# A change to a kernel

A Trainium2 kernel in Tile for eight cores. Each change is traced through the code before it is run; then its result is given, and at the end why.

## The inputs

From the reference program:

~~~python
D_MODEL = 1024
BATCH = 1
SEQ = 512
DEPTH = 1
CHUNK = 64
N_META = 16
HEAD_DIM = 64
N_HEADS = (D_MODEL // 2) // HEAD_DIM
N_KV_HEADS = 2
GQA_RATIO = N_HEADS // N_KV_HEADS
WINDOW = 128
WIN_CHUNKS = WINDOW // CHUNK
D_ATTN = N_HEADS * HEAD_DIM
D_KV = N_KV_HEADS * HEAD_DIM
POOL_WINDOWS = (2, 4, 8, 16)
N_POOL_GROUPS = len(POOL_WINDOWS)
D_POOL = D_MODEL // 2
POOL_GROUP_DIM = D_POOL // N_POOL_GROUPS
D_MIX = D_ATTN + D_POOL
D_IN = D_ATTN + 2 * D_KV + D_POOL
N_EXPERTS = 32
TOP_K = 4
D_EXPERT = D_MODEL
SWIGLU_LIMIT = 7.0
SWIGLU_ALPHA = 1.702
MOE_BLOCK = 256
EPS = 1e-5
NEG = -1e30
kernel_name = "hymba_swa_sink_pool_moe_streaming"
_drawn_inputs = setup_float32
def setup_float32(seed: int = 0) -> dict:
    key = jax.random.key(0)
    ks = jax.random.split(key, 20)
    f32 = jnp.float32
    nrm = lambda k, shape, s: (jax.random.normal(k, shape, f32) * s).astype(f32)
    return {
        "x": nrm(ks[0], (BATCH, SEQ, D_MODEL), 1.0),
        "meta_tokens": nrm(ks[1], (N_META, D_MODEL), 1.0),
        "norm_mix_g": 1.0 + nrm(ks[2], (DEPTH, D_MODEL), 0.02),
        "w_in": nrm(ks[3], (DEPTH, D_MODEL, D_IN), D_MODEL ** -0.5),
        "b_in": nrm(ks[4], (DEPTH, D_IN), 0.02),
        "attn_sinks": nrm(ks[5], (DEPTH, N_HEADS), 0.5),
        "w_pool": nrm(ks[6], (DEPTH, N_POOL_GROUPS, POOL_GROUP_DIM, POOL_GROUP_DIM), POOL_GROUP_DIM ** -0.5),
        "pool_scale": 1.0 + nrm(ks[7], (DEPTH, D_POOL), 0.02),
        "w_out": nrm(ks[8], (DEPTH, D_MIX, D_MODEL), D_MIX ** -0.5),
        "norm_ffn_g": 1.0 + nrm(ks[9], (DEPTH, D_MODEL), 0.02),
        "w_router": nrm(ks[10], (DEPTH, D_MODEL, N_EXPERTS), D_MODEL ** -0.5),
        "b_router": nrm(ks[11], (DEPTH, N_EXPERTS), 0.01),
        "w_gate": nrm(ks[12], (DEPTH, N_EXPERTS, D_MODEL, D_EXPERT), D_MODEL ** -0.5),
        "b_gate": nrm(ks[13], (DEPTH, N_EXPERTS, D_EXPERT), 0.02),
        "w_up": nrm(ks[14], (DEPTH, N_EXPERTS, D_MODEL, D_EXPERT), D_MODEL ** -0.5),
        "b_up": nrm(ks[15], (DEPTH, N_EXPERTS, D_EXPERT), 0.02),
        "w_down": nrm(ks[16], (DEPTH, N_EXPERTS, D_EXPERT, D_MODEL), D_EXPERT ** -0.5),
        "b_down": nrm(ks[17], (DEPTH, N_EXPERTS, D_MODEL), 0.02),
        "norm_final_g": 1.0 + nrm(ks[18], (D_MODEL,), 0.02),
    }
def setup_float32(seed=0):
    import zlib
    import numpy as np
    out = dict(_drawn_inputs(seed))
    spreads = {}
    factors = {'attn_sinks': 6.04, 'b_gate': 7.062, 'b_up': 8.0, 'b_down': 6.756, 'norm_final_g': 2.907}
    for name, (base, spread) in spreads.items():
        noise = np.random.default_rng([zlib.crc32(name.encode()), seed]).standard_normal(out[name].shape)
        drawn = base * np.exp(spread * noise) if base else spread * noise
        out[name] = __import__('jax').numpy.asarray(drawn.astype(out[name].dtype))
    for name, factor in factors.items():
        out[name] = (out[name] * factor).astype(out[name].dtype)
    return out
def setup_inputs():
    return {k: jnp.asarray(v).astype(jnp.bfloat16) for k, v in setup_float32(0).items()}
~~~

## The kernel

This version passes the check below.

~~~python
from concourse import mybir
import concourse.bass as bass
BF = mybir.dt.bfloat16
F32 = mybir.dt.float32
AF = mybir.ActivationFunctionType
OP = mybir.AluOpType
AX = mybir.AxisListType
GROUPS = [list(range(8))]
CAP = 96
NBX = (512 - 1) // CAP
NQ = 4
CH = 256
ENG = mybir.EngineType
NEG = -1.0e30
def input_shard_spec():
    e = ("core_a", "core_b", "hbm")
    s = {}
    for n in ("w_gate", "w_up", "w_down"):
        s[n] = (None, e, None, None)
    for n in ("b_gate", "b_up"):
        s[n] = (None, e, None)
    return s
def kernel(tc, ins, outs):
    nc = tc.nc
    V, S, G, PE = nc.vector, nc.scalar, nc.gpsimd, nc.tensor
    SYNC = mybir.DependencyInfo(mybir.DependencyClass.Sync, mybir.DependencyReason.DATA)
    x, meta = ins["x"], ins["meta_tokens"]
    w_in = ins["w_in"][0].rearrange("(k p) c -> p k c", p=128)
    w_out = ins["w_out"][0].rearrange("(k p) c -> p k c", p=128)
    from contextlib import ExitStack
    es = ExitStack()
    with es:
        cp = es.enter_context(tc.sbuf_pool(name="const", bufs=1))
        wp = es.enter_context(tc.sbuf_pool(name="wring", bufs=18))
        psp = es.enter_context(tc.psum_pool(name="ps", bufs=1))
        rot = [0]
        def ps(p, shape, dt=F32, b=None):
            if b is None:
                b = rot[0] % 8
                rot[0] += 1
            t = psp.tile([128, 512], F32, name="ps", tag=f"b{b}")
            n = 1
            for s_ in shape:
                n *= s_
            v = t[:] if dt == F32 else t[:].bitcast(dt)
            v = v[:p, :n]
            if len(shape) == 2:
                v = v.rearrange("p (a b) -> p a b", a=shape[0])
            elif len(shape) == 3:
                v = v.rearrange("p (a b c) -> p a b c", a=shape[0], b=shape[1])
            return v
        es.enter_context(tc.manual_schedule(engines={
            ENG.PE, ENG.DVE, ENG.Activation, ENG.Pool, ENG.SP}))
        fmsg = cp.tile([64, 1024], BF, name="fmsg")
        gates = cp.tile([64, 32], F32, name="gates")
        evf = cp.tile([128, 4, 1024], BF, name="evf")
        evg = cp.tile([128, 4, 32], F32, name="evg")
        y8 = [cp.tile([64, 8, CH], BF, name=f"y8_{c}") for c in range(4)]
        fin = cp.tile([64, 8, 2, 512], BF, name="fin")
        hres = cp.tile([64, 1024], F32, name="hres")
        gf = cp.tile([64, 1024], BF, name="gf")
        vc2 = cp.tile([128, 76], F32, name="vc2")
        ap_ = tc.sbuf_pool(name="attn", bufs=1)
        ap = ap_.__enter__()
        xo = ap.tile([64, 1024], BF, name="xo")
        xm = ap.tile([80, 1024], BF, name="xm")
        wkv = ap.tile([128, 8, 256], BF, name="wkv")
        wq = ap.tile([128, 8, 512], BF, name="wq")
        wpi = ap.tile([128, 8, 512], BF, name="wpi")
        wo = ap.tile([128, 8, 1024], BF, name="wo")
        vt1 = ap.tile([8, 128], BF, name="vt1")
        vt2 = ap.tile([76, 128], BF, name="vt2")
        brow = ap.tile([1, 768], BF, name="brow")
        mrow = ap.tile([2, 4, 145], BF, name="mrow")
        skt = ap.tile([2, 4], BF, name="skt")
        wpool = ap.tile([128, 4, 128], BF, name="wpool")
        wr = ap.tile([128, 8, 32], BF, name="wr")
        br = ap.tile([64, 32], BF, name="br")
        bd = ap.tile([32, 1024], BF, name="bd")
        stream = []
        def sload(out, in_, eng=None):
            d = (eng or nc.sync).dma_start(out=out, in_=in_)
            if len(stream) >= 4:
                tc.add_manual_dep(d.ins, stream[-4].ins.name, SYNC, reason="queue depth")
            stream.append(d)
            return d
        def sload2(out, in_):
            sload(out[:, 0:4, :], in_[:, 0:4, :])
            sload(out[:, 4:8, :], in_[:, 4:8, :])
        def rows(dst, src):
            nc.sync.dma_start(out=dst, in_=src.rearrange("(k p) -> k p", p=128))
        V.memset(mrow[:], 0.0)
        sload(wq[:, 0:4, 0:256], w_in[:, 0:4, 0:256], nc.scalar)
        sload(wq[:, 4:8, 0:256], w_in[:, 4:8, 0:256], nc.scalar)
        S.dma_start(out=vt1[:], in_=ins["norm_mix_g"][0].rearrange("(k p) -> k p", p=128))
        S.dma_start(out=brow[:], in_=ins["b_in"][:, 0:768])
        pid_s = nc.sync.partition_id()
        nc.sync.dma_start(out=xo[:], in_=x[0, bass.ds(pid_s * 64, 64), :])
        prev = nc.sync.snap(((pid_s + 7) % 8) * 64)
        nc.sync.dma_start(out=xm[16:80, :], in_=x[0, bass.ds(prev, 64), :])
        nc.sync.dma_start(out=xm[0:16, :], in_=meta[:, :])
        sload2(wkv[:], w_in[:, :, 512:768])
        nc.sync.dma_start(out=skt[:], in_=ins["attn_sinks"][0].rearrange("(j h) -> h j", h=2))
        sload2(wq[:, :, 256:512], w_in[:, :, 256:512])
        sload2(wpi[:, :, 0:256], w_in[:, :, 768:1024])
        nc.sync.dma_start(out=wpool[:], in_=ins["w_pool"][0].rearrange("g c e -> c g e"))
        rows(vt2[0:4, :], ins["pool_scale"][0])
        rows(vt2[4:12, :], ins["norm_ffn_g"][0])
        sload2(wpi[:, :, 256:512], w_in[:, :, 1024:1280])
        nc.sync.dma_start(out=vt2[12:44, :], in_=ins["b_gate"][0].rearrange("e (k p) -> (e k) p", p=128))
        nc.sync.dma_start(out=vt2[44:76, :], in_=ins["b_up"][0].rearrange("e (k p) -> (e k) p", p=128))
        sload2(wo[:, :, 0:256], w_out[:, :, 0:256])
        nc.sync.dma_start(out=wr[:], in_=ins["w_router"][0].rearrange("(k p) e -> p k e", p=128))
        sload2(wo[:, :, 256:512], w_out[:, :, 256:512])
        nc.sync.dma_start(out=br[:], in_=ins["b_router"][0:1, :].broadcast_to([64, 32]))
        sload2(wo[:, :, 512:768], w_out[:, :, 512:768])
        nc.sync.dma_start(out=bd[:], in_=ins["b_down"][0])
        sload2(wo[:, :, 768:1024], w_out[:, :, 768:1024])
        nc.sync.dma_start(out=gf[:], in_=ins["norm_final_g"][None, :].broadcast_to([64, 1024]))
        gu = {}
        dn = {}
        wgv = ins["w_gate"][0].rearrange("e (k p) f -> e p k f", p=128)
        wuv = ins["w_up"][0].rearrange("e (k p) f -> e p k f", p=128)
        wdv = ins["w_down"][0].rearrange("e (k p) f -> e p k f", p=128)
        def wtile(src):
            t = wp.tile([128, 8, 256], BF, name="wt", tag="wt")
            sload2(t, src)
            return t
        def load_gu(e, qs):
            for q in qs:
                gu[e, q, 0] = wtile(wgv[e][:, :, q * 256:(q + 1) * 256])
                gu[e, q, 1] = wtile(wuv[e][:, :, q * 256:(q + 1) * 256])
        def load_dn(e):
            for c in range(4):
                dn[c, e] = wtile(wdv[e][:, :, c * CH:(c + 1) * CH])
        load_gu(0, (0, 1, 2, 3))
        load_gu(1, (0,))
        load_dn(0)
        load_gu(1, (1, 2, 3))
        ones = cp.tile([128, 128], BF, name="ones")
        V.memset(ones[:], 1.0)
        ident = cp.tile([128, 128], BF, name="ident")
        G.affine_select(out=ident[:], in_=ones[:], compare_op=OP.is_equal, fill=0.0, base=0,
                        pattern=[[-1, 128]], channel_multiplier=1)
        mhalf = cp.tile([128, 2], F32, name="mhalf")
        V.memset(mhalf[:], -0.5)
        ss = ap.tile([128, 2], F32, name="ss")
        V.memset(ss[:], 1.0)
        ssa = ap.tile([64, 1], F32, name="ssa")
        ssb = ap.tile([80, 1], F32, name="ssb")
        qbd = ap.tile([128, 4, 128], BF, name="qbd")
        V.memset(qbd[:], 0.0)
        ind = ap.tile([2, 128], BF, name="ind")
        G.affine_select(out=ind[:], in_=ones[0:2, :], compare_op=OP.is_ge, fill=0.0, base=0,
                        pattern=[[1, 128]], channel_multiplier=-64)
        G.affine_select(out=ind[:], in_=ind[:], compare_op=OP.is_ge, fill=0.0, base=63,
                        pattern=[[-1, 128]], channel_multiplier=64)
        warm = cp.tile([128, 1], F32, name="warm")
        S.activation(warm[:], mhalf[:, 0:1], AF.Exp)
        upper = cp.tile([128, 128], BF, name="upper")
        G.affine_select(out=upper[:], in_=ones[:], compare_op=OP.is_gt, fill=0.0, base=0,
                        pattern=[[1, 128]], channel_multiplier=-1)
        iota = cp.tile([128, CAP], BF, name="iota")
        G.iota(iota[:], pattern=[[1, CAP]], base=1, channel_multiplier=0,
               allow_small_or_imprecise_dtypes=True)
        identf = cp.tile([128, 128], F32, name="identf")
        G.tensor_copy(identf[:], ident[:])
        mtab = ap.tile([128, 8], F32, name="mtab")
        V.memset(mtab[:], 1.0)
        V.memset(mtab[:, 0:1], 0.0)
        pid_v = nc.vector.partition_id()
        msel = ap.tile([128, 1], F32, name="msel")
        V.tensor_copy(msel[:], mtab[:, bass.ds(pid_v, 1)])
        mneg = ap.tile([128, 1], F32, name="mneg")
        V.tensor_scalar(mneg[:], msel[:], 1.0, -NEG, OP.subtract, OP.mult)
        for j in range(4):
            V.tensor_scalar(mrow[:, j, 80:144], ones[0:2, 0:64], mneg[0:2, :], None, OP.mult)
        cc = es.enter_context(tc.collective(
            replica_groups=GROUPS, sems=10,
            shared_outs=[evf[:], evg[:], fin[:]] + [t[:] for t in y8]))
        uT = ap.tile([128, 8, 144], BF, name="uT")
        def rstd_of(out, s_, n):
            V.tensor_scalar(out, s_, 1.0 / n, 1e-5, OP.mult, OP.add)
            G.tensor_tensor(out, out, mhalf[0:out.shape[0], 0:out.shape[1]], OP.pow)
        wps = ps(128, [128], b=0)
        def spin(n):
            for i in range(n):
                PE.matmul(wps, lhsT=ones[:], rhs=ones[:], start=(i == 0), stop=(i == n - 1))
        def spin_at(n, b):
            t = ps(128, [128], b=b)
            for i in range(n):
                PE.matmul(t, lhsT=ones[:], rhs=ones[:], start=(i == 0), stop=(i == n - 1))
        spin(36)
        gps1 = ps(128, [8], BF, b=1)
        PE.transpose(gps1, vt1[:], ident[0:8, 0:8])
        gmix = ap.tile([128, 8], F32, name="gmix")
        jka = ap.tile([64, 1024], BF, name="jka", tag="hTj")
        jkb = ap.tile([80, 1024], BF, name="jkb", tag="u80")
        S.activation(jka[:], xo[:], AF.Square, accum_out=ssa[:])
        V.scalar_tensor_tensor(jkb[:], xm[:], 1.0, xm[:], OP.mult, OP.mult, accum_out=ssb[:])
        V.tensor_scalar(ss[0:64, 0:1], ssa[:], 1.0 / 1024, 1e-5, OP.mult, OP.add)
        V.tensor_scalar(ss[0:80, 1:2], ssb[:], 1.0 / 1024, 1e-5, OP.mult, OP.add)
        G.tensor_tensor(ss[:], ss[:], mhalf[:], OP.pow)
        V.tensor_copy(gmix[:], gps1)
        brd = ap.tile([1, 2, 2, 64], BF, name="brd")
        V.tensor_copy(brd[:], brow[:, 512:640].rearrange("a (g d) -> a g d", g=2).unsqueeze(2).broadcast_to([1, 2, 2, 64]))
        G.tensor_copy(mrow[:, :, 144], skt[:])
        us = []
        for (xt, n, col) in ((xo, 64, 0), (xm, 80, 1)):
            u = ap.tile([128, 1024], BF, name="u", tag=f"u{n}")
            V.tensor_scalar(u[:n, :], xt[:n, :], ss[:n, col:col + 1], None, OP.mult)
            us.append(u)
        hT = ap.tile([128, 2, 4, 64], F32, name="hT", tag="hTj")
        hps = [ps(128, [4, 64], b=6 + i) for i in range(2)]
        for d in range(8):
            PE.matmul(hps[d // 4][:, d % 4, :], lhsT=xo[:, d * 128:(d + 1) * 128], rhs=ident[0:64, 0:64],
                      start=(d % 4 == 0), stop=False)
        qps = [ps(128, [2, 64], b=2 + i) for i in range(2)]
        kps = ps(128, [2, 144], b=4)
        vpa = ps(80, [2, 128], b=5)
        for t in range(4):
            PE.matmul(qps[t // 2][:, t % 2, :], lhsT=brow[:, t * 128:(t + 1) * 128], rhs=ones[0:1, 0:64],
                      start=(t % 2 == 0), stop=False)
        for i in range(2):
            PE.matmul(vpa[:, i, :], lhsT=ones[0:1, :80], rhs=brow[:, 640:768], start=(i == 0), stop=False)
        for g in range(2):
            PE.matmul(kps[:, g, :], lhsT=brd[:, g, :, :].rearrange("p a b -> p (a b)"),
                      rhs=ones[0:1, 0:1].broadcast_to([1, 144]), start=(g == 0), stop=False)
        spin(14)
        wkd = ap.tile([128, 8, 2, 2, 64], BF, name="wkd")
        for g in range(2):
            G.tensor_copy(wkd[:, :, g, :, :], wkv[:, :, g * 64:g * 64 + 64].unsqueeze(2).broadcast_to([128, 8, 2, 64]))
        for i, (u, n, off) in enumerate(((us[0], 64, 0), (us[1], 80, 64))):
            tp = ps(128, [8, n], BF, b=i)
            for k in range(8):
                PE.transpose(tp[:, k, :], u[:n, k * 128:(k + 1) * 128], ident[:n, :n])
            V.tensor_tensor(uT[:, :, off:off + n], tp, gmix[:].unsqueeze(2).broadcast_to([128, 8, n]), OP.mult)
        for t in range(4):
            for k in range(8):
                PE.matmul(qps[t // 2][:, t % 2, :], lhsT=wq[:, k, t * 128:(t + 1) * 128], rhs=uT[:, k, 0:64],
                          start=False, stop=(k == 7 and t % 2 == 1))
        for g in range(2):
            for k in range(8):
                PE.matmul(kps[:, g, :], lhsT=wkd[:, k, g, :, :].rearrange("p a b -> p (a b)"),
                          rhs=uT[:, k, :], start=False, stop=(k == 7 and g == 1))
        for h in range(2):
            sl = slice(h * 64, h * 64 + 64)
            V.tensor_scalar(qbd[sl, 0:2, sl], qps[0][sl], 0.125, None, OP.mult)
            S.activation(qbd[sl, 2:4, sl], qps[1][sl], AF.Copy, scale=0.125)
        kT = ap.tile([128, 2, 144], BF, name="kT")
        V.tensor_copy(kT[:], kps)
        sps = [ps(128, [2, 145], b=i) for i in range(2)]
        for jj in range(2):
            PE.matmul(sps[jj], lhsT=ind[:], rhs=mrow[:, jj * 2:jj * 2 + 2, :], start=True, stop=False)
        for j in range(4):
            PE.matmul(sps[j // 2][:, j % 2, 0:144], lhsT=qbd[:, j, :], rhs=kT[:, j // 2, :], start=False,
                      stop=(j % 2 == 1))
        nm = ap.tile([128, 4], F32, name="nm")
        den = ap.tile([128, 4], F32, name="den")
        pe_ = ap.tile([128, 4, 145], F32, name="pe_")
        pb = ap.tile([128, 4, 144], BF, name="pb")
        for jj in range(2):
            V.tensor_reduce(nm[:, jj * 2:jj * 2 + 2], sps[jj], AX.X, OP.max, negate=True)
        for j in range(4):
            S.activation(pe_[:, j, :], sps[j // 2][:, j % 2, :], AF.Exp, bias=nm[:, j:j + 1],
                         accum_out=den[:, j:j + 1])
        for i, (n, off) in enumerate(((64, 0), (80, 64))):
            for k in range(8):
                PE.matmul(vpa[0:n, i, :], lhsT=uT[:, k, off:off + n], rhs=wkv[:, k, 128:256], start=False,
                          stop=(k == 7 and i == 1))
        ppss = []
        for gg in range(2):
            pps = ps(128, [2, 144], b=2 + gg)
            for g2 in range(2):
                g = gg * 2 + g2
                for k in range(8):
                    PE.matmul(pps[:, g2, :], lhsT=wpi[:, k, g * 128:(g + 1) * 128], rhs=uT[:, k, :],
                              start=(k == 0 and g2 == 0), stop=(k == 7 and g2 == 1))
            ppss.append(pps)
        vo = ap.tile([64, 2, 2, 64], BF, name="vo")
        vm = ap.tile([80, 2, 2, 64], BF, name="vm")
        pw = ap.tile([128, 4, 80], F32, name="pw")
        pmeta = ap.tile([128, 4, 16], F32, name="pmeta")
        vps2 = ps(128, [76], BF, b=4)
        PE.transpose(vps2, vt2[:], ident[0:76, 0:76])
        tpa = ps(64, [4, 128], BF, b=0)
        tpb = ps(80, [4, 128], BF, b=1)
        def vcopy(eng, vt_, n, i):
            eng(vt_[:], vpa[0:n, i, :].rearrange("p (g d) -> p g d", g=2).unsqueeze(2).broadcast_to([n, 2, 2, 64]))
        vcopy(S.copy, vo, 64, 0)
        vcopy(S.copy, vm, 80, 1)
        for jj in range(2):
            V.reciprocal(den[:, jj * 2:jj * 2 + 2], den[:, jj * 2:jj * 2 + 2])
            for j in (jj * 2, jj * 2 + 1):
                V.tensor_scalar(pb[:, j, :], pe_[:, j, 0:144], den[:, j:j + 1], None, OP.mult)
        for gg in range(2):
            gs = slice(gg * 2, gg * 2 + 2)
            S.copy(pw[:, gs, 16:80], ppss[gg][:, :, 0:64])
            S.copy(pmeta[:, gs, :], ppss[gg][:, :, 64:80])
        def pool_fix(gg):
            gs = slice(gg * 2, gg * 2 + 2)
            V.tensor_tensor(pw[:, gs, 0:16], ppss[gg][:, :, 128:144], pmeta[:, gs, :], OP.subtract)
            V.scalar_tensor_tensor(pw[:, gs, 0:16], pw[:, gs, 0:16], msel[:], pmeta[:, gs, :], OP.mult, OP.add)
        pTa = ap.tile([64, 4, 128], BF, name="pTa")
        pTb = ap.tile([80, 4, 128], BF, name="pTb")
        for j in range(4):
            PE.transpose(tpa[:, j, :], pb[:, j, 0:64], ident[:])
        for j in range(4):
            PE.transpose(tpb[:, j, :], pb[:, j, 64:144], ident[:])
        pool_fix(0)
        V.tensor_copy(pTa[:], tpa)
        S.copy(pTb[:], tpb)
        mixT = ap.tile([128, 8, 64], BF, name="mixT")
        ops_ = [ps(128, [2, 128], b=(5, 0)[i]) for i in range(2)]
        for half, (vv, pT) in enumerate(((vo, pTa), (vm, pTb))):
            for j in range(4):
                g = j // 2
                PE.matmul(ops_[g][:, j % 2, :], lhsT=vv[:, g, :, :].rearrange("p a b -> p (a b)"), rhs=pT[:, j, :],
                          start=(half == 0 and j % 2 == 0), stop=(half == 1 and j % 2 == 1))
        S.copy(vc2[:], vps2)
        pscale = vc2[:, 0:4]
        gffn = vc2[:, 4:12]
        bg = vc2[:, 12:44]
        bu = vc2[:, 44:76]
        pool_fix(1)
        dT = ap.tile([128, 4, 64], BF, name="dT")
        src = pw
        for lvl in range(4):
            w = 2 << lvl
            st = w // 2
            dst = ap.tile([128, 4, 80], F32, name=f"sw{lvl}")
            V.tensor_tensor(dst[:, lvl:4, w - 1:80], src[:, lvl:4, w - 1:80], src[:, lvl:4, w - 1 - st:80 - st], OP.add)
            V.scalar_tensor_tensor(dT[:, lvl, :], dst[:, lvl, 16:80], 1.0 / w, pw[:, lvl, 16:80], OP.mult, OP.subtract)
            src = dst
            if lvl == 0:
                V.tensor_copy(mixT[0:64, 0:2, :], ops_[0][0:64, :, 0:64])
                V.tensor_copy(mixT[64:128, 0:2, :], ops_[0][64:128, :, 64:128])
        S.copy(mixT[0:64, 2:4, :], ops_[1][0:64, :, 0:64])
        S.copy(mixT[64:128, 2:4, :], ops_[1][64:128, :, 64:128])
        def out_proj(ds, ks):
            for d in ds:
                for k in ks:
                    PE.matmul(hps[d // 4][:, d % 4, :], lhsT=wo[:, k, d * 128:(d + 1) * 128], rhs=mixT[:, k, :],
                              start=False, stop=(k == 7 and d % 4 == 3))
        out_proj((0, 1, 2, 3), (0, 1, 2, 3))
        yps = ps(128, [4, 64], b=2)
        for g in range(4):
            PE.matmul(yps[:, g, :], lhsT=wpool[:, g, :], rhs=dT[:, g, :], start=True, stop=True)
        V.tensor_tensor(mixT[:, 4:8, :], yps, pscale.unsqueeze(2).broadcast_to([128, 4, 64]), OP.mult)
        out_proj((4, 5, 6, 7), (0, 1, 2, 3))
        out_proj(range(8), (4, 5, 6, 7))
        wrf = ap.tile([128, 8, 32], F32, name="wrf")
        G.tensor_copy(wrf[:], wr[:])
        sq = ap.tile([128, 2, 4, 64], BF, name="sq")
        hg = ap.tile([128, 2, 4, 64], F32, name="hg")
        hgb = ap.tile([128, 2, 4, 64], BF, name="hgb")
        gfb = lambda i: gffn[:, i * 4:i * 4 + 4].unsqueeze(2).broadcast_to([128, 4, 64])
        V.tensor_tensor(hg[:, 0], hps[0], gfb(0), OP.mult)
        S.activation(sq[:, 1], hps[1], AF.Square)
        S.activation(sq[:, 0], hps[0], AF.Square)
        V.tensor_tensor(hg[:, 1], hps[1], gfb(1), OP.mult)
        V.tensor_copy(hgb[:, 0], hg[:, 0])
        S.copy(hgb[:, 1], hg[:, 1])
        spin_at(6, 5)
        sps1 = ps(64, [8], b=3)
        rps = ps(64, [64], b=0)
        for k in (4, 5, 6, 7, 0, 1, 2, 3):
            PE.matmul(sps1[:, 0:1], lhsT=sq[:, k // 4, k % 4, :], rhs=ones[:, 0:1], start=(k == 4), stop=(k == 3))
        for k in range(8):
            PE.matmul(rps[:, 0:32], lhsT=hg[:, k // 4, k % 4, :], rhs=wrf[:, k, :], start=(k == 0), stop=(k == 7))
        rs = ap.tile([64, 1], F32, name="rs")
        rstd_of(rs[:], sps1[:, 0:1], 1024)
        ftp = [ps(64, [512], BF, b=b) for b in (1, 4)]
        for k in range(8):
            PE.transpose(ftp[k // 4][:, (k % 4) * 128:(k % 4 + 1) * 128], hgb[:, k // 4, k % 4, :], ident[:])
        spin_at(24, 5)
        lg = ap.tile([64, 32], F32, name="lg")
        V.scalar_tensor_tensor(lg[:], rps[:, 0:32], rs[:], br[:], OP.mult, OP.add)
        t8 = ap.tile([64, 8], F32, name="t8")
        V.max(t8[:], lg[:])
        ntop = ap.tile([64, 1], F32, name="ntop")
        V.tensor_scalar(ntop[:], t8[:, 0:1], -1.0, None, OP.mult)
        el = ap.tile([64, 32], F32, name="el")
        S.activation(fmsg[:, 0:512], ftp[0], AF.Copy, scale=rs[:])
        V.tensor_scalar(fmsg[:, 512:1024], ftp[1], rs[:], None, OP.mult)
        S.activation(el[:], lg[:], AF.Exp, bias=ntop[:])
        gden = ap.tile([64, 1], F32, name="gden")
        em = ap.tile([64, 32], F32, name="em")
        V.scalar_tensor_tensor(em[:], lg[:], t8[:, 3:4], el[:], OP.is_ge, OP.mult, accum_out=gden[:])
        V.reciprocal(gden[:], gden[:])
        V.tensor_scalar(gates[:], em[:], gden[:], None, OP.mult)
        inc0 = cc.remote_dma_broadcast_einops(evf[:], fmsg[:], remote_sem=cc.sems[0],
                                              repeat="R (j p) c -> S (R p) j c", sizes={"j": 4})
        inc7 = cc.remote_dma_broadcast_einops(evg[:], gates[:], remote_sem=cc.sems[7],
                                              repeat="R (j p) c -> S (R p) j c", sizes={"j": 4})
        cc.wait_inc(cc.sems[7], inc7, acquire=[evg[:]])
        cc.wait_inc(cc.sems[0], inc0, acquire=[evf[:]])
        V.tensor_copy(hT[:, 0], hps[0])
        S.copy(hT[:, 1], hps[1])
        gT = ap.tile([32, 64], BF, name="gT")
        gtp = ps(32, [64])
        PE.transpose(gtp, gates[:], identf[0:64, 0:64])
        V.tensor_copy(gT[:], gtp)
        for hh in range(2):
            rps2 = ps(64, [512])
            for k in range(4):
                PE.transpose(rps2[:, k * 128:(k + 1) * 128], hT[:, hh, k, :], identf[:])
            S.copy(hres[:, hh * 512:(hh + 1) * 512], rps2)
        for hh in range(2):
            bps = ps(64, [512])
            PE.matmul(bps, lhsT=gT[:], rhs=bd[:, hh * 512:(hh + 1) * 512], start=True, stop=True)
            V.tensor_tensor(hres[:, hh * 512:(hh + 1) * 512], bps, hres[:, hh * 512:(hh + 1) * 512], OP.add)
        load_gu(2, (0,))
        ap_.__exit__(None, None, None)
        mp_ = tc.sbuf_pool(name="moe", bufs=1, reuse_waits="tile")
        mp = es.enter_context(mp_)
        ep = es.enter_context(tc.sbuf_pool(name="act", bufs=2, reuse_waits="tile"))
        gm = mp.tile([128, 4, 4], F32, name="gm")
        V.tensor_copy(gm[:], evg[:, :, bass.ds(pid_v * 4, 4)])
        mk = mp.tile([128, 16], BF, name="mk")
        V.tensor_scalar(mk[:], gm[:].rearrange("p j e -> p (j e)"), 0.0, None, OP.is_gt)
        gmb = mp.tile([128, 16], BF, name="gmb")
        S.activation(gmb[:], gm[:].rearrange("p j e -> p (j e)"), AF.Copy, scale=0.5)
        spin_at(24, 5)
        pps2 = ps(128, [16])
        for j in range(4):
            for i in range(j):
                PE.matmul(pps2[:, j * 4:j * 4 + 4], lhsT=ones[:], rhs=mk[:, i * 4:i * 4 + 4], start=(i == 0), stop=False)
            PE.matmul(pps2[:, j * 4:j * 4 + 4], lhsT=upper[:], rhs=mk[:, j * 4:j * 4 + 4], start=(j == 0), stop=True)
        posp = mp.tile([128, 16], F32, name="posp")
        V.scalar_tensor_tensor(posp[:], pps2, 1.0, mk[:], OP.add, OP.mult)
        pm = mp.tile([128, 4, 4, CAP], BF, name="pm")
        def onehot(e):
            for j in range(4):
                V.tensor_scalar(pm[:, e, j, :], iota[:], posp[:, j * 4 + e:j * 4 + e + 1], None, OP.is_equal)
        hid = mp.tile([128, 4, 8, CAP], BF, name="hid")
        sT = mp.tile([CAP, 4, 512], BF, name="sT")
        gsl = mp.tile([CAP, 4], F32, name="gsl")
        xgs = {}
        def do_gather(xg, pme):
            for hh in range(2):
                gps = ps(128, [4, CAP])
                for k in range(4):
                    for j in range(4):
                        kk = hh * 4 + k
                        PE.matmul(gps[:, k, :], lhsT=evf[:, j, kk * 128:(kk + 1) * 128], rhs=pme[:, j, :],
                                  start=(j == 0), stop=(j == 3))
                if hh == 0:
                    S.copy(xg[:, 0:4, :], gps)
                else:
                    V.tensor_copy(xg[:, 4:8, :], gps)
        def gather(e):
            xgs[e] = ep.tile([128, 8, CAP], BF, name="xg", tag="xg")
            do_gather(xgs[e], pm[:, e])
        def do_gate_up(e, q, xg, wg, wu, hout):
            ups = [ps(128, [2, CAP]) for _ in range(2)]
            for m, w in enumerate((wg, wu)):
                for f in range(2):
                    for k in range(8):
                        PE.matmul(ups[m][:, f, :], lhsT=w[:, k, f * 128:(f + 1) * 128], rhs=xg[:, k, :],
                                  start=(k == 0), stop=(k == 7))
            g1 = ep.tile([128, 2, CAP], BF, name="g1", tag="g1")
            u1 = ep.tile([128, 2, CAP], BF, name="u1", tag="u1")
            th = ep.tile([128, 2, CAP], BF, name="th", tag="th")
            for f in range(2):
                b = e * 8 + q * 2 + f
                V.tensor_scalar(g1[:, f, :], ups[0][:, f, :], bg[:, b:b + 1], 7.0, OP.add, OP.min)
                S.activation(u1[:, f, :], ups[1][:, f, :], AF.Identity, bias=bu[:, b:b + 1])
            S.activation(th[:], g1[:], AF.Tanh, scale=0.851)
            V.tensor_scalar(u1[:], u1[:], 7.0, -7.0, OP.min, OP.max)
            V.scalar_tensor_tensor(g1[:], th[:], 1.0, g1[:], OP.add, OP.mult)
            V.scalar_tensor_tensor(hout, u1[:], 1.0, g1[:], OP.add, OP.mult)
        def gate_up(e, q):
            do_gate_up(e, q, xgs[e], gu[e, q, 0], gu[e, q, 1], hid[:, e, q * 2:q * 2 + 2, :])
        def do_slots(pme, e, sTv, gv):
            tps = ps(CAP, [512], BF)
            for j in range(4):
                PE.transpose(tps[:, j * 128:(j + 1) * 128], pme[:, j, :], ident[:])
            V.tensor_copy(sTv, tps)
            gsp = ps(CAP, [4])
            for j in range(4):
                PE.matmul(gsp[:, 0:1], lhsT=pme[:, j, :], rhs=gmb[:, j * 4 + e:j * 4 + e + 1],
                          start=(j == 0), stop=(j == 3))
            V.tensor_copy(gv, gsp[:, 0:1])
        def scatter_prep(e):
            do_slots(pm[:, e], e, sT[:, e, :], gsl[:, e:e + 1])
        zt = mp.tile([64, 1024], F32, name="zt")
        y_sb = [mp.tile([128, 4, CH], BF, name=f"y{c}") for c in range(4)]
        zs = mp.tile([64, 4], F32, name="zs")
        osb = mp.tile([CAP, 4, 4, CH], BF, name="osb")
        ypart = mp.tile([128, 4, 4, CH], BF, name="ypart")
        zg = mp.tile([64, 1024], F32, name="zg")
        yps_ = {}
        def down(e, c, b=None):
            ops2 = ps(CAP, [CH], b=b)
            for k in range(8):
                PE.matmul(ops2, lhsT=hid[:, e, k, :], rhs=dn[c, e][:, k, :], start=(k == 0), stop=(k == 7))
            S.activation(osb[:, c, e, :], ops2, AF.Copy, scale=gsl[:, e:e + 1])
        def scatter(yp, c, j2, e, start, stop):
            for j1 in range(2):
                j = j2 * 2 + j1
                PE.matmul(yp[:, j1, :], lhsT=sT[:, e, j * 128:(j + 1) * 128], rhs=osb[:, c, e, :],
                          start=(start and j1 == 0), stop=(stop and j1 == 1))
        def evac2(dst, c, pair):
            V.tensor_copy(dst[:, 0:2, :], pair[0])
            S.copy(dst[:, 2:4, :], pair[1])
        def partial(c, second):
            pair = [ps(128, [2, CH]) for _ in range(2)]
            for j2 in range(2):
                if second:
                    PE.matmul(pair[j2], lhsT=ident[:], rhs=ypart[:, c, j2 * 2:j2 * 2 + 2, :], start=True, stop=False)
                    scatter(pair[j2], c, j2, 2, False, True)
                else:
                    scatter(pair[j2], c, j2, 0, True, False)
                    scatter(pair[j2], c, j2, 1, False, True)
            evac2(ypart[:, c], c, pair)
        def combine_pre(c, bb):
            yps_[c] = [ps(128, [2, CH], b=b) for b in bb]
            for j2 in range(2):
                PE.matmul(yps_[c][j2], lhsT=ident[:], rhs=ypart[:, c, j2 * 2:j2 * 2 + 2, :], start=True, stop=False)
        def combine_post(c, bb=None):
            fresh = c not in yps_
            if fresh:
                yps_[c] = [ps(128, [2, CH], b=b) for b in bb]
            for j2 in range(2):
                scatter(yps_[c][j2], c, j2, 3, fresh, True)
            if fresh:
                for j2 in range(2):
                    V.tensor_tensor(y_sb[c][:, j2 * 2:j2 * 2 + 2, :], yps_[c][j2],
                                    ypart[:, c, j2 * 2:j2 * 2 + 2, :], OP.add)
            else:
                evac2(y_sb[c], c, yps_[c])
            inc = cc.remote_dma_broadcast_einops(y8[c][:], y_sb[c][:], remote_sem=cc.sems[1 + c],
                                                 rearrange="R (S p) j c -> S (j p) R c")
            cc.wait_inc(cc.sems[1 + c], inc, acquire=[y8[c][:]])
        def reduce_chunk(c, b, base):
            cs = slice(c * CH, (c + 1) * CH)
            zp = ps(64, [CH], b=b)
            for r in range(8):
                PE.matmul(zp, lhsT=ident[0:64, 0:64], rhs=y8[c][:, r, :], start=(r == 0), stop=(r == 7))
            V.tensor_tensor(zt[:, cs], zp, base[:, cs], OP.add)
            zj = ep.tile([64, CH], BF, name="zj", tag="zj")
            S.activation(zj[:], zt[:, cs], AF.Square, accum_out=zs[:, c:c + 1])
            V.tensor_tensor(zg[:, cs], zt[:, cs], gf[:, cs], OP.mult)
        nbi = mp.tile([1, 8], mybir.dt.int32, name="nbi")
        cnt = mp.tile([1, 8], F32, name="cnt")
        mk32 = mp.tile([128, 4, 32], BF, name="mk32")
        ovengs = [ENG.PE, ENG.DVE, ENG.Activation, ENG.Pool, ENG.SP]
        def ld(i, hi):
            return nc.values_load(nbi[0:1, i:i + 1], engines=ovengs, min_val=0, max_val=hi)
        def count_tokens():
            V.tensor_scalar(mk32[:], evg[:], 0.0, None, OP.is_gt)
            cps = ps(128, [64])
            for j in range(4):
                PE.matmul(cps[:, 0:32], lhsT=ones[:], rhs=mk32[:, j, :], start=(j == 0), stop=(j == 3))
            for j in range(4):
                PE.matmul(cps[:, 32:36], lhsT=ones[:], rhs=mk[:, j * 4:j * 4 + 4], start=(j == 0), stop=(j == 3))
            V.tensor_reduce(cnt[:, 4:5], cps[0:1, 0:32], AX.X, OP.max)
            V.tensor_copy(cnt[:, 0:4], cps[0:1, 32:36])
            V.tensor_copy(nbi[:, 0:5], cnt[:, 0:5])
        def extra_blocks():
            n_max = ld(4, 512)
            with tc.If(n_max > CAP):
                G.memset(ypart[:], 0.0)
                for e in range(4):
                    n = ld(e, 512)
                    V.tensor_copy(oposb[:], posp[:].rearrange("p (j e) -> p j e", e=4)[:, :, e])
                    for b in range(NBX):
                        with tc.If(n > CAP * (b + 1)):
                            one_block(e)
                incx = 0
                for c in range(4):
                    incx += cc.remote_dma_broadcast_einops(y8[c][:], ypart[:, c], remote_sem=cc.sems[8],
                                                           rearrange="R (S p) j c -> S (j p) R c")
                cc.wait_inc(cc.sems[8], incx, acquire=[t[:] for t in y8])
                for c in range(4):
                    reduce_chunk(c, c, zt)
                final_norm()
                incx = cc.remote_dma_broadcast_einops(evf[:], zo[:].rearrange("p h c -> p (h c)"), remote_sem=cc.sems[9],
                                                      repeat="R (j p) c -> S (R p) j c", sizes={"j": 4})
                cc.wait_inc(cc.sems[9], incx, acquire=[evf[:]])
                for r in range(8):
                    nc.sync.dma_start(out=outs[0][0, r * 64:(r + 1) * 64, :].rearrange("(j p) c -> p j c", j=4),
                                      in_=evf[r * 16:(r + 1) * 16])
        oposb = mp.tile([128, 4], F32, name="oposb")
        opm = mp.tile([128, 4, CAP], BF, name="opm")
        oxg = mp.tile([128, 8, CAP], BF, name="oxg")
        ohid = mp.tile([128, 8, CAP], BF, name="ohid")
        osT = mp.tile([CAP, 512], BF, name="osT")
        ogs = mp.tile([CAP, 1], F32, name="ogs")
        oo = mp.tile([CAP, CH], BF, name="oo")
        ow = [mp.tile([128, 8, 256], BF, name=f"ow{i}") for i in range(2)]
        def one_block(e):
            V.tensor_scalar(oposb[:], oposb[:], float(-CAP), None, OP.add)
            for j in range(4):
                V.tensor_scalar(opm[:, j, :], iota[:], oposb[:, j:j + 1], None, OP.is_equal)
            do_gather(oxg, opm)
            do_slots(opm, e, osT[:], ogs[:])
            for q in range(NQ):
                cq = slice(q * 256, (q + 1) * 256)
                G.dma_start(out=ow[0][:], in_=wgv[e][:, :, cq])
                G.dma_start(out=ow[1][:], in_=wuv[e][:, :, cq])
                do_gate_up(e, q, oxg, ow[0], ow[1], ohid[:, q * 2:q * 2 + 2, :])
            for c in range(4):
                w = ow[c % 2]
                G.dma_start(out=w[:], in_=wdv[e][:, :, c * CH:(c + 1) * CH])
                op2 = ps(CAP, [CH])
                for k in range(8):
                    PE.matmul(op2, lhsT=ohid[:, k, :], rhs=w[:, k, :], start=(k == 0), stop=(k == 7))
                S.activation(oo[:], op2, AF.Copy, scale=ogs[:])
                for j2 in range(2):
                    yp = ps(128, [2, CH])
                    for j1 in range(2):
                        j = j2 * 2 + j1
                        PE.matmul(yp[:, j1, :], lhsT=osT[:, j * 128:(j + 1) * 128], rhs=oo[:],
                                  start=(j1 == 0), stop=(j1 == 1))
                    yv = ypart[:, c, j2 * 2:j2 * 2 + 2, :]
                    V.tensor_tensor(yv, yp, yv, OP.add)
        onehot(0)
        gather(0)
        for e in range(1, 4):
            onehot(e)
        gate_up(0, 0)
        for e in range(4):
            for q in range(1, NQ):
                gate_up(e, q)
                if q == 1:
                    scatter_prep(e)
                    if e < 3:
                        gather(e + 1)
                if e == 2:
                    partial(q - 1, False)
                if e == 3 and q < 3:
                    partial(q + 1, True)
            if e < 3:
                gate_up(e + 1, 0)
                if e == 2:
                    partial(3, False)
            if e == 1:
                count_tokens()
            if e == 0:
                load_dn(1)
                load_gu(2, (1, 2, 3))
                load_gu(3, (0,))
            if e < 3:
                for c in range(4):
                    down(e, c)
                    if e == 2 and c > 1:
                        partial(c - 2, True)
            if e == 1:
                load_dn(2)
                load_gu(3, (1, 2, 3))
                load_dn(3)
        combine_pre(0, (4, 5))
        combine_pre(3, (6, 7))
        down(3, 0, 0)
        down(3, 1, 1)
        combine_post(0)
        down(3, 2, 0)
        combine_post(1, (2, 3))
        combine_pre(2, (4, 5))
        down(3, 3, 1)
        combine_post(2)
        combine_post(3)
        for c in range(4):
            reduce_chunk(c, c, hres)
        zr = mp.tile([64, 1], F32, name="zr")
        zo = mp.tile([64, 2, 512], BF, name="zo")
        ov_ = outs[0][0].rearrange("(r p) (h c) -> p r h c", r=8, h=2)
        def final_norm():
            V.tensor_reduce(zr[:], zs[:], AX.X, OP.add)
            rstd_of(zr[:], zr[:], 1024)
            V.tensor_scalar(zo[:, 0, :], zg[:, 0:512], zr[:], None, OP.mult)
            S.activation(zo[:, 1, :], zg[:, 512:1024], AF.Copy, scale=zr[:])
        final_norm()
        incs = [cc.remote_dma_broadcast_einops(fin[:, :, hh, :], zo[:, hh, :], remote_sem=cc.sems[5 + hh],
                                               repeat="R p c -> S p R c") for hh in range(2)]
        for hh in range(2):
            cc.wait_inc(cc.sems[5 + hh], incs[hh], acquire=[fin[:, :, hh, :]])
            nc.sync.dma_start(out=ov_[:, :, hh, :], in_=fin[:, :, hh, :])
        extra_blocks()
~~~

## The check

Each version is built for the chip and then run in the instruction-level simulator with its race detector on. The run must end, and the outputs must be finite and agree with the reference within bounds. A version can fail by a data race, a semaphore race, a deadlock, NaN or inf, wrong values, a read of memory that it has not written, or a refusal by the build. The simulator fills memory that was never written with NaN and refuses most reads of bytes that still belong to an earlier tile. Tile gives a tile its slot at its first write; tiles of one tag take their slots in the order in which the code first writes them, while other ready work may be reordered; a deadlock over slots is found when the kernel is built. The race detector takes semaphore waits and drains, with what follows from them, as order. Queue order serves between TensorE's matmuls and transposes, except in the row-tile case below; on another engine it does not order a compute instruction's write after an earlier compute instruction's read, whatever the distance. It also counts as data races, when nothing orders them, two engines on one PSUM bank and 32-partition quadrant, reads included; two matmuls from different row tiles of one tiling mode into one bank and quadrant; and two Pool instructions in which different Q7 cores both read or both write the same 16 partitions, the cores being counted from each operand's start partition. A wait on an engine's compute instruction covers its earlier compute instructions. Most reads of SBUF or PSUM bytes last written under another tensor's name are refused, padding included.

## Change 1, to the kernel above

~~~diff
--- before.py
+++ after.py
@@ -6,7 +6,7 @@
 OP = mybir.AluOpType
 AX = mybir.AxisListType
 GROUPS = [list(range(8))]
-CAP = 96
+CAP = 64
 NBX = (512 - 1) // CAP
 NQ = 4
 CH = 256
@@ -561,6 +561,8 @@
         def extra_blocks():
             n_max = ld(4, 512)
             with tc.If(n_max > CAP):
+                for hh in range(2):
+                    G.tensor_copy(ofin[:, hh, :], fin[:, :, hh, 0])
                 G.memset(ypart[:], 0.0)
                 for e in range(4):
                     n = ld(e, 512)
@@ -582,6 +584,7 @@
                 for r in range(8):
                     nc.sync.dma_start(out=outs[0][0, r * 64:(r + 1) * 64, :].rearrange("(j p) c -> p j c", j=4),
                                       in_=evf[r * 16:(r + 1) * 16])
+        ofin = mp.tile([64, 2, 8], BF, name="ofin")
         oposb = mp.tile([128, 4], F32, name="oposb")
         opm = mp.tile([128, 4, CAP], BF, name="opm")
         oxg = mp.tile([128, 8, CAP], BF, name="oxg")
~~~

### Trace

1. The hunks.
 - `CAP = 64`: `NBX` goes from 5 to 511 // 64 = 7. All `[.., CAP]` shapes shrink: `iota`, `pm`, `hid`, `sT`, `gsl`, `osb`, `xg`, `g1`/`u1`/`th`, the `o*` tiles, the PSUM views, and the `If` thresholds.
 - Inside `tc.If(n_max > CAP)`: two `G.tensor_copy(ofin[:, hh, :], fin[:, :, hh, 0])`, placed before `G.memset(ypart[:], 0.0)`.
 - New tile `ofin`, [64, 2, 8] BF, 32 bytes per partition.

2. Is the `If` now entered? 512 tokens × 4 picks over 32 experts average exactly 64 per expert. The maximum exceeds 64 unless every expert gets exactly 64, so the branch is expected to run. `n_max` comes from `evg`, which holds all 512 tokens on every core, so all eight agree. The collectives inside are met by all.

3. Main path shapes. `gps` is 4 × 64 = 256 fp32, `ups` 128, `tps` 64 partitions × 512 bf16: each fits one bank. `scatter` has K = 64 from partition 0 and M = 128. Does `combine_pre` (K = 128) followed by a K = 64 scatter into the same bank conflict as row tiles? The check names different row tiles of one tiling mode. All K = 64 operands here start at partition 0, and K = 128 is another size. The same mix occurs in `hps` (`xo` K = 64, then `wo` K = 128). No conflict shows.

4. Token coverage. The main pass matches `posp` 1..64. In `one_block`, `oposb` drops by 64 per trip: b = 0 covers 65..128, b = 3 covers 257..320, b = 6 covers 449..512. Thresholds run 64, 256, 448. Unselected tokens have `posp` 0 and go negative. `iota` 1..64 is exact in bf16. Every pick is counted once, and empty slots give zero columns, hence finite values.

5. New operands. `fin[:, :, hh, 0]` is [64, 8] with step 1024 elements, and `ofin[:, hh, :]` is [64, 8]; both are SBUF, which Pool may touch. `fin` is filled by the remote broadcasts and acquired by `cc.wait_inc(cc.sems[5 + hh], incs[hh], acquire=[fin[:, :, hh, :]])` for both halves before `extra_blocks()`. Both copies start at partition 0, so the same Q7 cores serve the same rows. `ofin` is never read.

6. Can a fast core overwrite `y8` on a slow core still in `reduce_chunk`? Each core sends `zo` only after `zr`, which sums all four `zs`, each after the matmuls over `y8`. Receiving both halves of `fin` therefore proves that all cores finished reading. The new copies hold Pool on that. `G.memset(ypart[:])` follows on Pool, and the check says that a wait on an engine's compute instruction covers its earlier compute instructions. The broadcast reads `ypart` after that memset, directly or through `V.tensor_tensor(yv, yp, yv, OP.add)`. A core with no extra block is still held by the memset. This closes.

7. Second use of `evf`. A core sends its second `zo` only after the `sems[8]` wait for the summed `incx`. Each peer sent its `ypart` after its gathers, through hid, down and add. All reads of `evf` therefore precede the overwrite. `sems[8]` waits for all four broadcasts together, so no partial count can satisfy it; `sems[9]` has one use.

8. Values. `ypart` goes to `y8` as `(j p) R c`, the layout of `y_sb`. `reduce_chunk(c, c, zt)` adds onto the old `zt`. `ssa` is first written over unwritten memory in the passing run, so `accum_out` overwrites. The second `final_norm` recomputes `zr` and `zo`. `evf[(R p), j, c]` is token R·64 + j·16 + p, matching `"(j p) c -> p j c"`.

9. Is `outs[0]` written twice without order? `ov_[:, :, hh, :]` is written from `fin`, then the eight row DMAs write it again on the same SP queue. The Trainium skill's DMA page says the queue does not order them; a semaphore is needed. Tile is stated to track WAW through access history and to place all semaphores; whether that history includes the kernel's DRAM outputs is not shown. No printed line bypasses it. The first DMAs also precede several exchanges, which is time, not order.

10. `ow` reuse, the PSUM rotation and the `zo` rewrite stay under Tile tracking. Tiles with CAP in the free dimension shrink while `ofin` adds 32 bytes, so space is not a concern.

11. Weighing: the riskiest new access is the remote rewrite of `y8`, closed by the `fin` copies ahead of the `ypart` memset. The double write of `outs[0]` remains a residual risk. The forecast is a pass.

Verdict before the run: it passes the check (chance of passing: 71 in 100).

### Result

The version passed the check.

## Why change 1 passed

A near version failed with a data race:

~~~text
concourse.bass_interp.WorkerRaceCondition: Worker process crashed during simulation: 1 (exit code 1), 2 (exit code 1), 3 (exit code 1), 4 (exit code 1), 5 (exit code 1), 6 (exit code 1), 7 (exit code 1), 8 (exit code 1)
Worker 1 raised bass_rust.RaceCondition: Multi-core race on y8_0_109: prior op issued by core 0, current op issued by core 1 (detected on core 0)
WRITE(y8_0_109) without proper synchronization with prior op READ(y8_0_109) which is core 0 PE instruction #2497, but this WRITE is only synchronized with core 0 PE instructions through #2493.
[cut]
~~~

From that version to this one:

~~~diff
--- before.py
+++ after.py
@@ -562,4 +562,6 @@
             n_max = ld(4, 512)
             with tc.If(n_max > CAP):
+                for hh in range(2):
+                    G.tensor_copy(ofin[:, hh, :], fin[:, :, hh, 0])
                 G.memset(ypart[:], 0.0)
                 for e in range(4):
@@ -583,4 +585,5 @@
                     nc.sync.dma_start(out=outs[0][0, r * 64:(r + 1) * 64, :].rearrange("(j p) c -> p j c", j=4),
                                       in_=evf[r * 16:(r + 1) * 16])
+        ofin = mp.tile([64, 2, 8], BF, name="ofin")
         oposb = mp.tile([128, 4], F32, name="oposb")
         opm = mp.tile([128, 4, CAP], BF, name="opm")
~~~

The weak place is the second use of `y8`. Inside the `If`, each core pushes `ypart` into every core's `y8`, while a slower core may still be in its first `reduce_chunk`, whose matmuls read `rhs=y8[c][:, r, :]`.

`cc.wait_inc(cc.sems[5 + hh], incs[hh], acquire=[fin[:, :, hh, :]])` executes nothing by itself; later accesses of `fin` wait for the count (a settled fact of the tools). Without the copies, the only reader is the SP DMA into `ov_`, which does not hold the push.

`G.tensor_copy(ofin[:, hh, :], fin[:, :, hh, 0])` makes Pool wait for `zo` from all eight cores. Each `zo` follows `zr`, all four `zs` and so every `y8` matmul. `G.memset(ypart[:], 0.0)` comes next on Pool, and the push reads `ypart` after it.

The near version differs by these copies and the tile `ofin`. Its core 1 write to `y8_0_109` was ordered with core 0's PE only through #2493, while the read was #2497. Likely Pool's `pow` on `zr` gave that lesser order: it needs core 0's chunk 3 send, which follows core 0's scatters but not its `reduce_chunk(0)`.

The `CAP = 96` kernel has no copies either; likely its `If` was not taken on these inputs (counts not printed).

On a chip. No chip run of this version is shown, and a pass in the simulator leaves that open.

The trace in hindsight. The forecast was right, and step 6 decided it: receipt of `fin` proves that all peers finished reading `y8`, the copies hold Pool on that, and the memset and push follow. The near version's message confirms it.

Recounted: 511 // 64 = 7, 512 × 4 / 32 = 64 per expert, blocks 65..128, 257..320 and 449..512, a `fin` step of 1024 elements, and 32 bytes for `ofin`.

The pass settles, for the simulator only, the doubt of step 9 over the double write of `outs[0]`. That step rested on Tile's unprinted tracking of DRAM outputs, and step 10 on unprinted tracking for the `zo` rewrite. Step 2's taken branch fits the near version's race.

To carry over. When a remote push reuses a buffer that peers may still be reading, find an instruction on the push's dependency path that actually reads data sent after those reads. By default a `wait_inc` with `acquire=` executes nothing by itself; an access of the acquired buffer that the push itself waits for holds the push.
